# A change to a kernel

A Trainium2 kernel in raw Bass. Each change is traced through the code before it is run; then its result is given, and at the end why.

## The inputs

From the reference program:

~~~python
D_MODEL = 1024
BATCH = 1
SEQ = 512
DEPTH = 2
N_MIXERS = 2
N_A_LAYERS = (DEPTH + N_MIXERS - 1) // N_MIXERS
N_B_LAYERS = DEPTH // N_MIXERS
D_FF = 4 * D_MODEL
RMS_EPS = 1e-6
ROPE_THETA = 10000.0
N_MOD = 6
D_RNN = 1280
LRU_BLOCKS = 5
LRU_BLOCK = D_RNN // LRU_BLOCKS
CONV_WIDTH = 4
LRU_C = 8.0
N_HEADS = 16
HEAD_DIM = D_MODEL // N_HEADS
KV_DIM = HEAD_DIM
IDX_HEADS = 8
IDX_DIM = 64
TOPK_MAX = 256
Q_BLOCK = 128
B_WIDTHS = (N_HEADS * HEAD_DIM, KV_DIM, KV_DIM, IDX_HEADS * IDX_DIM, IDX_DIM, IDX_HEADS)
B_IN = sum(B_WIDTHS)
B_SPLITS = tuple(int(v) for v in np.cumsum(B_WIDTHS)[:-1])
GRID_W = 64
CTX_LEN = 256
NORM_EPS = 1e-6
GDN_HEADS = 8
GDN_DK = 64
GDN_DV = 64
GDN_CONV = 5
GDN_CHUNK = 64
GDN_QK_W = GDN_HEADS * GDN_DK
GDN_V_W = GDN_HEADS * GDN_DV
MLA_HEADS = 8
MLA_NOPE = 64
MLA_ROPE = 32
MLA_V = 64
MLA_Q_LORA = 256
MLA_KV_LORA = 128
NA_HEADS = 8
NA_DIM = 64
NA_WIN_H = 8
NA_WIN_W = 16
NA_W = NA_HEADS * NA_DIM
GQA_HEADS = 8
GQA_KV_HEADS = 2
def setup_inputs(seed=0):
    out = dict(first_inputs(seed))
    for name, value in second_inputs(seed + 1).items():
        if name != "x":
            out[name + "_2"] = value
    return out
def setup_inputs(seed=0):
    import zlib
    import numpy as np
    out = dict(_drawn_inputs(seed))
    spreads = {}
    factors = {'norm_mix_g': 3.137,
     'norm_ffn_g': 3.414,
     'a_conv_b': 3.861,
     'a_gate_r_b': 8.0,
     'a_gate_i_b': 8.0,
     'b_q_norm_g': 8.0,
     'b_k_norm_g': 8.0,
     'b_mod_2': 6.067,
     'g_pre_mix_2': 5.113,
     'g_post_mix_2': 7.026,
     'g_pre_ffn_2': 4.87,
     'g_post_ffn_2': 21.812,
     'gdn_a_log_2': 3.469,
     'gdn_out_norm_2': 8.0,
     'mla_q_norm_2': 8.0,
     'mla_w_q_up_2': 3.057,
     'mla_kv_norm_2': 8.0,
     'na_rpb_2': 64.0,
     'gqa_q_norm_2': 21.572,
     'gqa_k_norm_2': 8.0}
    for name, (base, spread) in spreads.items():
        noise = np.random.default_rng([zlib.crc32(name.encode()), seed]).standard_normal(out[name].shape)
        drawn = base * np.exp(spread * noise) if base else spread * noise
        out[name] = jnp.asarray(drawn.astype(out[name].dtype))
    for name, factor in factors.items():
        out[name] = (out[name] * factor).astype(out[name].dtype)
    return out
~~~

## The kernel

This version passes the check below. Parts that the changes do not touch are left out, as marked.

~~~python
from contextlib import ExitStack
import numpy as np
import concourse.bass as bass
from concourse import mybir
F32 = mybir.dt.float32
F32R = mybir.dt.float32r
ALU = mybir.AluOpType
ACT = mybir.ActivationFunctionType
AXX = mybir.AxisListType.X
S, C, ST = 512, 256, 768
NEG = -1.0e30
GONE = -3.0e38
PANEL = 32
NSLOT = 2
# ... lines 15 to 21 left out
E_IN = (16, 17, 20, 18, 0, 1, 19, 2, 3, 12, 4, 5, 13, 6, 7, 14, 8, 9, 10, 11, 15)
# ... lines 23 to 80 left out
CONSTS = {}
# ... lines 82 to 89 left out
PARAMS = {}
# ... lines 91 to 121 left out
    col = p % 64
# ... lines 123 to 147 left out
    def up(self, *events):
        self.n += self.step
        for ev in events:
            self.when[ev] = self.n
        return self.sem, self.step
    def now(self):
        return self.sem, self.n
# ... lines 155 to 160 left out
    def at(self, *event):
        for s in self.all:
            if event in s.when:
                return s.sem, s.when[event]
        assert Stage.counting, (self.name, event)
        return self.pe.sem, 0
# ... lines 167 to 172 left out
    def wait_ge(self, sem, value):
        if value > self.had.get(id(sem), 0):
            self.e.wait_ge(sem, value)
            self.had[id(sem)] = value
# ... lines 177 to 179 left out
        self.mm, self.tr = e.matmul, e.transpose
# ... lines 181 to 183 left out
        self.act, self.tables = e.activation, e.preload_act_table_set
# ... lines 185 to 187 left out
        self.tt, self.ts, self.cp, self.memset = e.tensor_tensor, e.tensor_scalar, e.tensor_copy, e.memset
# ... lines 189 to 191 left out
        self.stt, self.rec, self.red = e.scalar_tensor_tensor, e.reciprocal, e.tensor_reduce
# ... lines 193 to 199 left out
def col(x, w=128):
    return slice(x * w, (x + 1) * w)
# ... lines 202 to 240 left out
LOG_EXP = "natural_log_exp_and_others"
# ... lines 242 to 259 left out
    def done(self, name, k, m, n=1):
        i = self.where[name, k, m] + n - 1
        return [("panel", i // PANEL)] if self.final[i // PANEL, name in SPLIT] == i else []
class Modulation:
    count = 0
    def __init__(self, st, jobs, alloc_tiles, d_ada, sems, early=()):
        self.st, self.jobs, self.d_ada, self.sems, self.early = st, jobs, d_ada, sems, early
# ... lines 267 to 290 left out
        _, conds, bias, MOD = self.jobs[j]
# ... lines 292 to 306 left out
def program(nc, d_w, d_ada, d_const, d_rope, d_par, d_cond, d_rpb, d_x, d_ctx, d_out):
    with ExitStack() as es:
        with nc.sbuf_tensor("SB", [128, SBW], F32) as SB:
            pass
        PSB = es.enter_context(nc.psum_tensor("PSB", [128, 8 * 512], F32))
        pos = [0]
        def sem(name):
            return es.enter_context(nc.semaphore(name))
        def alloc(n):
            a = SB[:, pos[0]:pos[0] + n]
            pos[0] += n
            assert pos[0] <= SBW, pos[0]
            return a
        def tiles(n, w):
            a = alloc(n * w)
            return [a[:, i * w:(i + 1) * w] for i in range(n)]
        cst, parm = alloc(NCONST), alloc(NPARAM)
        K = {n: cst[:, o:o + w] for n, (o, w) in CONSTS.items()}
        Pm = {n: parm[:, o:o + w] for n, (o, w) in PARAMS.items()}
        ident, ones = K["ident"], K["ones"]
# ... lines 327 to 339 left out
        def small(n):
            a = SMALL[:, spos[0]:spos[0] + n]
            spos[0] += n
            assert spos[0] <= 380
            return a
        banks = [PSB[:, i * 512:(i + 1) * 512] for i in range(8)]
        arena0 = pos[0] = -(-pos[0] // 64) * 64
# ... lines 347 to 370 left out
        W = Weights(wslot, [sem(f"panel_landed{i}") for i in range(NSLOT)])
# ... lines 372 to 376 left out
        def rounded_tiles(name, n, w, at=None):
# ... lines 378 to 386 left out
        def stage(name, at=arena0):
# ... lines 388 to 391 left out
        def after(e, st):
            i = stages.index(st)
            if i:
                for s, n in stages[i - 1].ends():
                    e.wait_ge(s, n)
        LAT, BOTH = [(0, S)], [(0, S), (S, C)]
# ... lines 398 to 405 left out
        later_landed = sem("later_landed")
        assert LATER >= 3072
        def modulation(st, jobs, early=()):
            return Modulation(st, jobs, tiles, d_ada, ada_landed, early)
        def mod_jobs(i, cs, first=0, end=12):
            m = len(cs)
            MOD = MOD1[:, 48 * i:48 * i + 48] if i < 2 else MOD2[:, 96 * (i - 2):96 * (i - 2) + 96]
            bias = Pm["ada_b"][:, 48 * i:48 * i + 48] if i < 2 else Pm["mod_b"][:, 48 * (i - 2):48 * (i - 2) + 48]
# ... lines 414 to 426 left out
        def linear(e, st, g0, ring, name, mts, nkt, xs, chunks, ready, m=128, each=None, free=0):
            g = g0
            for i, mt in enumerate(mts):
                if each:
                    each(i)
                for k in range(nkt):
                    t, landed = W.tile(name, k, mt)
                    e.wait_ge(*landed)
                    for c, (lo, n) in enumerate(chunks):
# ... lines 436 to 439 left out
                        done = [("mm", g + c)] if k == nkt - 1 else []
# ... lines 441 to 464 left out
            def act(self, e, A, j):
                if j < self.groups:
                    p, t, (hf, hr, lr) = self.group(j)
                    e.wait_ge(*W.landed(p))
                    if j >= len(self.bufs):
                        e.wait_ge(*self.st.at("group_used", self.e0 + j - len(self.bufs)))
                    e.act(hr, t, ACT.Copy).then_inc(*A.up(("hi", self.e0 + j)))
# ... lines 472 to 513 left out
            def act(self, e, A, j):
                if j < self.groups:
                    p, t, (_, hr, _) = self.group(j)
                    e.wait_ge(*W.landed(p))
                    if j >= 3:
                        e.wait_ge(*self.st.at("group_used", j - 3 if j < 5 else j - 2))
                    e.act(hr, t, ACT.Copy).then_inc(*A.up(("hi", j)))
        def linear3(e, st, g0, ring, sp, name, mts, ks, xs, chunks, ready, each=None, free=0):
            g = g0
            for i, mt in enumerate(mts):
                if each:
                    each(i)
                for x, k in enumerate(ks):
# ... lines 527 to 538 left out
                    for c, (lo, n) in enumerate(chunks):
                        b = banks[ring[(g + c) % len(ring)]]
                        ins = e.mm(b[:, 0:n], wl, xh[:, lo:lo + n], False, last)
                        done = [("mm", g + c)] if last else []
# ... lines 543 to 548 left out
        def opening3(e, st, ring, sp, tiles_, nk, xs, chunks, ready, ks=range(16)):
# ... lines 550 to 567 left out
        def turn3(e, st, g0, ring, sp, name, mts, ks, xs, chunks, ready):
            for c, (lo, n) in enumerate(chunks):
                for x, k in enumerate(ks):
                    for w in ready(x, lo):
                        e.wait_ge(*w)
                    for i, mt in enumerate(mts):
# ... lines 574 to 584 left out
                        done = ([("mm", g)] if last else []) + (used if c == len(chunks) - 1 else [])
# ... lines 586 to 590 left out
        def inv_rms(e, A, r, lo, n, waits, key, count=1024.0):
# ... lines 592 to 607 left out
        def rglru(mod):
            st = stage("rglru")
            P, A, D, G = st.all
            H, SQ = tiles(8, S), tiles(2, S)
# ... lines 612 to 625 left out
            def sp(e):
# ... lines 627 to 647 left out
            def pe(e):
# ... lines 649 to 664 left out
                for f, name in gates:
                    for k in range(2):
# ... lines 667 to 671 left out
                        done = [("mm", g)] if k else []
# ... lines 673 to 827 left out
        def awake(e, count, at):
            for _ in range(count):
                e.mm(at, ident, ident)
# ... lines 831 to 836 left out
        def add_square(v, D, st, acc, t, mt, lo=0, n=S):
# ... lines 838 to 862 left out
        def ffn1(i, mod):
# ... lines 864 to 867 left out
            T = banks[4:7]
            R, acc = tiles(2, S), alloc(ST)
            SQ = R
# ... lines 871 to 882 left out
            def sp(e):
# ... lines 884 to 1008 left out
            def act(self, e, A, h):
                if h < self.n:
                    y = par(h % 2)
                    for w in self.ready(h):
                        e.wait_ge(*w)
                    if h >= 4:
                        e.wait_ge(*self.st.at("score", 2 * self.nqb * (h // 2 - 1) - 1))
                    e.act(self.slots(h)[0][1][y, :], self.queries(h)[y, :], ACT.Copy, scale=-1.0).then_inc(*A.up(("q_hi", h)))
# ... lines 1017 to 1026 left out
        class Attention:
# ... lines 1028 to 1038 left out
            def steps(self):
                n = len(self.items)
                for i in range(n + 5):
                    pair = (i - 5) // 2 if i >= 5 and i % 2 and i - 5 < n else None
                    done = None
                    if i >= 6 and i % 2 == 0:
                        p, _, b = self.items[i - 6]
                        done = next((k for k, (cp, _, end) in enumerate(self.chunks) if cp == p and end == b + 1), None)
# ... lines 1047 to 1097 left out
            def act(self, e, hook=None):
                st, A = self.st, self.st.act
                u = self.u0
                for i, s, _, t, _, done in self.steps():
                    if hook:
                        u = hook(i, u)
                    if done is not None:
                        p, b0, end = self.chunks[done]
                        n = (end - b0) * 128
                        e.wait_ge(*st.at("value", (p * self.nqb + end) - 1))
                        ahead = [] if self.rest else [("attended", done)]
                        e.act(self.out(p)[:, b0 * 128:b0 * 128 + n], self.obanks[done % len(self.obanks)][:, 0:n], ACT.Copy).then_inc(
                            *A.up(("out_hi", done), *ahead))
                    if t is not None:
                        nk = self.nkeys(self.items[t][2])
                        for lo in range(0, nk, 512):
                            n = min(512, nk - lo)
                            e.wait_ge(*st.at("transposed", u))
                            if t >= 3:
                                e.wait_ge(*st.at("value", (t - 3) // 2))
                            e.act(self.PT[t % 3][:, lo:lo + n], self.tbanks[u % 2][:, 0:n], ACT.Copy).then_inc(*A.up(("tbank", u), ("p_T", t)))
                            u += 1
                    if self.parts and s is not None and s % self.nqb == 0:
                        self.parts.act(e, A, s // self.nqb + 2)
                    if s is not None:
                        p, hh, b = self.items[s]
                        h, nk, ps = 2 * p + hh, self.nkeys(b), self.scores(s, self.nkeys(b))
                        mx, m2, s1, rc = self.scratch(s)
                        pb = self.SB_[s % 4]
                        n = self.mask(h, b)
                        e.wait_ge(*st.at("neg_max", s))
                        if s >= 4:
                            e.wait_ge(*st.at("p_read", s - 4))
                        if n is None:
                            e.act(pb[:, 0:nk], ps[:, 0:nk], ACT.Exp, bias=mx, scale=-1.0 if self.parts else 1.0, accum_out=s1).then_inc(
                                *A.up(("exp", s), ("score_read", s)))
                        else:
                            e.act(pb[:, 0:nk], pb[:, 0:nk], ACT.Exp, bias=mx, scale=-1.0, accum_out=s1).then_inc(*A.up(("exp", s)))
            def dve(self, v, hook=None):
                st, D = self.st, self.st.dve
                u = self.u0
                for i, s, x, t, _, done in self.steps():
# ... lines 1140 to 1143 left out
                    if s is not None:
                        p, hh, b = self.items[s]
                        h, nk, ps = 2 * p + hh, self.nkeys(b), self.scores(s, self.nkeys(b))
                        mx, m2, s1, rc = self.scratch(s)
# ... lines 1148 to 1176 left out
                    if x is not None:
                        mx, m2, s1, rc = self.scratch(x)
# ... lines 1179 to 1190 left out
        class HeadNorm:
# ... lines 1192 to 1195 left out
            def bank(self, i, c):
                u = self.uses.index((i, c))
                before = self.uses[u - len(self.hbanks)] if u >= len(self.hbanks) else None
                return self.hbanks[u % len(self.hbanks)], before
            def act_square(self, e, A, i, evacuated):
                st, sq = self.st, self.SQ[i % len(self.SQ)]
# ... lines 1202 to 1206 left out
            def pe(self, e, P, i):
                st, sq = self.st, self.SQ[i % len(self.SQ)]
                for c, (lo, n) in enumerate(self.chunks(i)):
                    b, before = self.bank(i, c)
# ... lines 1211 to 1214 left out
            def act(self, e, A, i):
                st, r = self.st, self.RST[i % len(self.RST)]
                if i >= len(self.RST):
                    e.wait_ge(*st.at("normed", i - len(self.RST)))
                for c, (lo, n) in enumerate(self.chunks(i)):
                    b, _ = self.bank(i, c)
                    e.wait_ge(*st.at("head_sum", i, c))
                    e.act(r[:, lo:lo + n], b[:, 0:n], ACT.Ln, scale=1.0 / self.count, bias=K["eps"]).then_inc(
                        *A.up(("head_ln", i, c)))
                    e.wait_ge(*A.now())
                    e.act(r[:, lo:lo + n], r[:, lo:lo + n], ACT.Exp, scale=-0.5).then_inc(*A.up(("head_rms", i, c)))
# ... lines 1226 to 1246 left out
            def act(self, e, A, i):
                st = self.st
                e.wait_ge(*st.at("turn", i))
                if i >= len(self.T):
                    e.wait_ge(*st.at("turned", i - len(self.T)))
                e.act(self.T[i % len(self.T)], self.b, ACT.Copy).then_inc(*A.up(("turn_sin", i)))
# ... lines 1253 to 1271 left out
        def squares_act(e, A, st, mt, x, acc, SQ, lo=0, n=S):
# ... lines 1273 to 1275 left out
        def dsa(mod):
# ... lines 1277 to 1289 left out
            HQ, HR, RT = tiles(3, S), tiles(2, S), tiles(2, S)
# ... lines 1291 to 1312 left out
            def sp(e):
# ... lines 1314 to 1558 left out
        class Post:
# ... lines 1560 to 1565 left out
            def pe(self, e, P):
# ... lines 1567 to 1570 left out
                for lo, n, _, w in self.todo:
                    e.wait_ge(*st.at("sq", 14 + w))
                    e.mm(self.pbanks[w][:, 0:n], ones, self.SQ[w][:, 0:n], False, True).then_inc(*P.up(("post_sum", w)))
                if self.more:
                    awake(e, 14, banks[6][:, 256:384])
                    for lo, n, xs, w in self.todo:
                        for f in range(8):
                            e.wait_ge(*st.at("post_square", w, f))
                            e.mm(rx(lo, n), ones, self.Y[f][:, lo:lo + n], f == 0, f == 7).then_inc(
                                *P.up(("next_sum", w)))
                    awake(e, 14, banks[0][:, 0:128])
            def act(self, e, A):
                st = self.st
                for lo, n, _, w in self.todo:
                    inv_rms(e, A, self.pbanks[w][:, 0:n], lo, n, [st.at("post_sum", w)], "post")
                if self.following:
                    for j in range(2):
                        ahead_act(e, self.following, j)
                if self.more:
                    for lo, n, xs, w in self.todo:
                        for f in range(8):
                            e.wait_ge(*st.at("added", w, f))
                            e.act(self.Y[f][:, lo:lo + n], xs[f], ACT.Square).then_inc(*A.up(("post_square", w, f)))
                        inv_rms(e, A, rx(lo, n), lo, n, [st.at("next_sum", w)], "next")
# ... lines 1595 to 1615 left out
        def even(m):
            st = stage("even")
            P, A, D, G = st.all
            QKV = tiles(12, ST)
            third = rounded_tiles("even_third", 1, GROUP * 128, -(-pos[0] // 64) * 64)[0]
            GT = tiles(4, ST)
            MIXb = SB[:, pos[0]:pos[0] + 8 * ST]
            H = pairs(8, ST)
            RAW = tiles(4, ST)
            AB = alloc(6 * 32)
# ... lines 1626 to 1632 stand in the diff
            HQ = tiles(3, ST)
            assert pos[0] <= xc0
            WS.append((XCR[:, 0:GROUP * 128].bitcast(F32), XCR[:, 0:GROUP * 128]))
            pos[0] = xc0 + GROUP * 128
            HR = tiles(1, ST)
            assert pos[0] <= x0 + 8 * ST
            pos[0] = after_weights
            HR += tiles(1, ST)
            hn = HeadNorm(st, lambda i: BOTH, banks[6:8], 1.0, lambda i: 0.125 if i < 4 else 1.0, QKV[0:8], HQ, HR)
            ABR = HQ[0][0:32, :]
            ring = (0, 1, 2, 3, 4, 5)
            GG, z, z2, mx, spx, GL, ea = alloc(96), alloc(96), alloc(96), alloc(96), alloc(96), alloc(96), alloc(16)
            PG, PB = z, z2
            assert pos[0] <= kept
            v3 = lambda a: a.rearrange("p (b c) -> p b c", b=6)
            spill_landed = sem("spill_landed")
            at = {mt: p for p, mt in enumerate(E_IN)}
            results = [mt for mt in E_IN if mt != 20]
# ... lines 1651 to 1657 stand in the diff
                e.load(spill, XREG).then_inc(spill_landed, 16)
                e.load(cst[:, 0:LATER], d_const[:, 0:LATER]).then_inc(later_landed, 16)
                for mt in E_IN:
                    panels(e, "e_in", 7, mt)
# ... lines 1662 to 1665 left out
            def pe(e):
                after(e, st)
                ready = lambda x, lo: [st.at("h", x if lo == 0 else 8 + x)]
                g = opening3(e, st, ring, hv, [("e_in", E_IN[0]), ("e_in", E_IN[1])], 8, H, BOTH, ready)
                for p, mt in enumerate(E_IN[2:], 2):
                    if p == 8:
# ... lines 1672 to 1677 stand in the diff
                        g = linear3(e, st, g, ring, hv, "e_in", [mt], range(8), H, BOTH, ready)
                    if mt == 18:
                        gate_columns_pe(e)
                    if mt == 0:
# ... lines 1682 to 1690 left out
            def gate_inputs_pe(e):
                for k in range(8):
# ... lines 1693 to 1695 left out
                    for c, (lo, n) in enumerate(BOTH):
# ... lines 1697 to 1700 left out
                        done = ([("ab_row", c)] if k == 7 else []) + (used if c else [])
                        if done:
                            ins.then_inc(*P.up(*done))
            def gate_columns_pe(e):
                e.wait_ge(*st.at("ab_read", 1))
                for b in range(6):
                    e.tr(banks[6][:, 32 * b:32 * b + 32], ABR[:, col(b)], ident[0:32, 0:32]).then_inc(*P.up(("ab_sum", b)))
            def gate_sums_pe(e):
                e.wait_ge(later_landed, 16)
# ... lines 1710 to 1713 left out
                e.mm(banks[7][:, 96:192], ones, GG).then_inc(*P.up(("g_sums",)))
            def act(e):
# ... lines 1716 to 1720 left out
                for p, mt in enumerate(E_IN):
                    if p == 2:
                        e.wait_ge(*st.at("h", 15))
                        e.wait_ge(spill_landed, 16)
                    if mt == 20:
                        for c, (lo, n) in enumerate(BOTH):
                            e.wait_ge(*st.at("ab_row", c))
                            e.act(ABR[:, lo:lo + n], banks[6 + c][0:32, 0:n], ACT.Copy).then_inc(*A.up(("ab_read", c)))
                        hv.act(e, A, p + 3)
                        continue
                    for c, (lo, n) in enumerate(BOTH):
# ... lines 1732 to 1734 left out
                        if mt >= 16:
                            e.act(RAW[mt - 16][:, lo:lo + n], ps, ACT.Copy).then_inc(*A.up(("bank", g)))
                        elif mt >= 12:
                            e.act(GT[mt - 12][:, lo:lo + n], ps, ACT.Tanh, scale=0.5).then_inc(*A.up(("gate_tanh", 2 * mt + c)))
                        else:
# ... lines 1740 to 1743 left out
                            e.act(PADS[mt % 2][:, off:off + n], ps, ACT.Copy).then_inc(*A.up(("bank", g), ("padded", 2 * mt + c)))
                    hv.act(e, A, p + 3)
                    if mt < 12:
                        e.wait_ge(*st.at("taps"))
                        for c, (lo, n) in enumerate(BOTH):
                            off = 518 if c else 2
                            e.wait_ge(*st.at("padded", 2 * mt + c))
                            e.act(QKV[mt][:, lo:lo + n], PADS[mt % 2][:, off - 2:off - 2 + n], ACT.Copy, scale=cw[:, mt:mt + 1]).then_inc(
                                *A.up(("first_tap", 2 * mt + c)))
                    if mt == 18:
                        e.wait_ge(*st.at("ab_sum", 5))
                        e.act(AB, banks[6][:, 0:192], ACT.Copy).then_inc(*A.up(("ab",)))
                        e.wait_ge(*A.now())
                        e.act(v3(B), v3(AB)[:, :, 16:32], ACT.Tanh, scale=0.5).then_inc(*A.up(("beta_tanh",)))
                        e.act(ea, Pm["alog"], ACT.Exp).then_inc(*A.up(("ea",)))
                        e.wait_ge(*st.at("minus_abs"))
                        e.act(z, z, ACT.Exp).then_inc(*A.up(("exp_minus_abs",)))
                    if mt == 0:
                        e.wait_ge(*st.at("g_sums"))
                        e.act(NG, banks[7][:, 0:96], ACT.Copy, scale=-1.0).then_inc(*A.up(("ng",)))
                        e.act(EG, banks[7][:, 0:96], ACT.Exp).then_inc(*A.up(("eg",)))
                        e.act(GL, banks[7][:, 96:192], ACT.Exp).then_inc(*A.up(("g_gl",)))
                    if mt == 19:
                        e.wait_ge(*st.at("g_ft"))
                        e.act(FT, FT, ACT.Exp).then_inc(*A.up(("ft",)))
                        for i in range(2):
                            e.wait_ge(*st.at("rows_T", 1))
                            e.act(ROWS[:, i * 128:(i + 1) * 128], banks[7][0:96, 192 + 128 * i:320 + 128 * i], ACT.Copy,
                                  scale=(-1.0, 1.0)[i]).then_inc(*A.up(("rows", i)))
# ... lines 1773 to 1778 stand in the diff
                            x = QKV[mt][:, lo:lo + n]
                            e.wait_ge(*st.at("conv", 2 * mt + c))
                            e.act(PADS[mt % 2][:, off:off + n], x, ACT.Tanh).then_inc(*A.up(("silu_tanh", 2 * mt + c)))
                    if mt < 8:
                        hn.act_square(e, A, mt, lambda c: st.at("silu", 2 * mt + c))
            def dve(v):
                pre = Pm["gpm"][:, 0:8]
                v.stt(gl, m[1][0], 1.0, pre, ALU.add, ALU.mult).then_inc(*D.up())
                v.stt(gc, m[1][1], 1.0, pre, ALU.add, ALU.mult).then_inc(*D.up())
                v.wait_ge(*D.now())
                after(v, st)
# ... lines 1790 to 1797 stand in the diff
                        hn.dve(v, D, normed_at[p])
                    if mt >= 16:
                        continue
                    for c, (lo, n) in enumerate(BOTH):
                        g = first_of[mt] + c
                        ps = banks[ring[g % 6]][:, 0:n]
                        if mt >= 12:
                            x = GT[mt - 12][:, lo:lo + n]
# ... lines 1806 to 1808 left out
                        pd, off, x = PADS[mt % 2], 518 if c else 2, QKV[mt][:, lo:lo + n]
                        w = lambda j: cw[:, j * 12 + mt:j * 12 + mt + 1]
# ... lines 1811 to 1814 left out
                    if p in normed_at and mt < 12:
                        hn.dve(v, D, normed_at[p])
                    for c, (lo, n) in enumerate(BOTH if mt < 12 else ()):
                        g, pd, off, x = 2 * mt + c, PADS[mt % 2], 518 if c else 2, QKV[mt][:, lo:lo + n]
# ... lines 1819 to 1822 left out
            def decays_dve(v):
                v.wait_ge(*st.at("ab"))
                v.tt(v3(spx), v3(AB)[:, :, 0:16], Pm["dtb"].unsqueeze(1).broadcast_to([128, 6, 16]), ALU.add).then_inc(*D.up())
# ... lines 1826 to 1831 left out
                v.ts(B, B, 0.5, 0.5, ALU.mult, ALU.add).then_inc(*D.up())
# ... lines 1833 to 1845 left out
            def pool(e):
# ... lines 1847 to 1851 left out
                e.wait_ge(*st.at("h", 15))
                e.wait_ge(spill_landed, 16)
                for x, pd in enumerate(PADS):
                    for y, lo in enumerate((0, 514, 516, 774)):
# ... lines 1856 to 1871 stand in the diff
                  for y in range(2)]
            RT = tiles(2, S)
            att = Attention(st, 4, 6,
                            lambda h, b, l, n: [(QK[(h // 2) % 2][h % 2][0][0:96, col(b)],
                                                 QK[(h // 2) % 2][h % 2][1][0:96, (0 if b < 4 else S) + l:(0 if b < 4 else S) + l + n])],
                            lambda h, b, j: VT[(0 if b < 4 else 4) + j][:, h * 64:h * 64 + 64],
                            lambda b: ST if b < 4 else C, lambda h, b: None,
                            lambda p: OUT[p], lambda h: [st.at("q", h, 1), st.at("k", h, 1), st.at("q_turned", h), st.at("k_pe", 3)],
# ... lines 1880 to 1885 stand in the diff
                after(e, st)
                panels(e, "kvv", 0, 0)
                for h in range(8):
# ... lines 1889 to 1891 left out
                gdn_front["sp"](e)
            def project_pe(e, h, u):
# ... lines 1894 to 1897 left out
                for k in range(2):
                    t, landed = W.tile("qup", k, h)
                    e.wait_ge(*landed)
                    for c, (lo, n) in enumerate(BOTH):
                        done = [("transposed", u + c)] if k else []
                        e.mm(tb[(u + c) % 2][0:96, 0:n], t[:, 0:96], QD[k][:, lo:lo + n], k == 0, k == 1).then_inc(
                            *P.up(*done, *(W.done("qup", k, h) if c else [])))
                u += 2
                t, landed = W.tile("kvk", 0, h)
                e.wait_ge(*landed)
                for c, (lo, n) in enumerate(BOTH):
                    e.wait_ge(*st.at("tbank", u + c - 2))
                    e.mm(tb[(u + c) % 2][0:64, 0:n], t[:, 0:64], KVD[:, lo:lo + n]).then_inc(
# ... lines 1911 to 1914 left out
                e.mm(tb[u % 2][0:96, 0:S], K["rot32"][0:96, 0:96], qh[0:96, 0:S]).then_inc(*P.up(("transposed", u), ("q_turn", h)))
                return u + 1
            def project_act(e, h, u):
                qh, kh = QK[h // 2 % 2][h % 2]
                for dst, rows, key in ((qh, 96, "q"), (kh, 64, "k")):
                    for c, (lo, n) in enumerate(BOTH):
                        e.wait_ge(*st.at("transposed", u))
                        if h >= 4 and key == "q" and c == 0:
                            e.wait_ge(*st.at("score", 12 * (h // 2 - 1) - 1))
                        e.act(dst[0:rows, lo:lo + n], tb[u % 2][0:rows, 0:n], ACT.Copy).then_inc(*A.up(("tbank", u), (key, h, c)))
                        u += 1
                return u + 1
            def project_dve(v, h, u):
# ... lines 1928 to 1930 left out
                v.tt(RT[h % 2][64:96, :], tb[(u + 4) % 2][64:96, 0:S], K["sinM"][64:96, :], ALU.mult).then_inc(
                    *D.up(("tbank", u + 4), ("q_sin", h)))
                return u + 5
            def project_pool(e, h):
                q = QK[h // 2 % 2][h % 2][0][64:96, 0:S]
                e.wait_ge(*st.at("q_turn", h))
                e.tt(q, q, K["cosM"][64:96, :], ALU.mult).then_inc(*G.up())
# ... lines 1938 to 1940 left out
            project_at = {4: 2, 8: 3, 16: 4, 20: 5, 24: 6, 28: 7}
            def hooked(project, front):
                def hook(i, u):
# ... lines 1944 to 1993 stand in the diff
                att.act(e, hooked(lambda h, x: project_act(e, h, x), lambda i: gdn_front["act"](e, i)))
            def dve(v):
                v.wait_ge(later_landed, 16)
                after(v, st)
# ... lines 1998 to 2011 stand in the diff
                    u = project_dve(v, h, u)
                att.dve(v, hooked(lambda h, x: project_dve(v, h, x), lambda i: gdn_front["dve"](v, i)))
            def pool(e):
                e.wait_ge(later_landed, 16)
                after(e, st)
                e.wait_ge(spill_landed, 16)
                k = KPE[64:96, 0:S]
                e.wait_ge(*st.at("k_turn"))
                e.tt(k, k, K["cosM"][64:96, :], ALU.mult).then_inc(*G.up())
                e.wait_ge(*G.now())
                e.wait_ge(*st.at("k_sin"))
                e.tt(k, k, RT[0][64:96, :], ALU.add).then_inc(*G.up())
                e.wait_ge(*G.now())
# ... lines 2025 to 2035 stand in the diff
                def later_heads(i):
                    if i in project_at:
                        e.wait_ge(*G.now())
# ... lines 2039 to 2042 left out
            return sp, pe, act, dve, pool
        def gdn(QKV, qkv0, GT, Ob, at):
            st = stage("gdn", at)
            P, A, D, G = st.all
            QT, KT, VT_ = QKV[0:4], QKV[4:8], QKV[8:12]
            O = [Ob[:, b * 512:(b + 1) * 512] for b in range(6)]
            KB, KB1, DECAY = alloc(512), alloc(512), tiles(2, 1024)
# ... lines 2050 to 2118 left out
            SQ = [dec(10)[:, 0:512], dec(10)[:, 512:1024], KB, KB1]
            squares = {5: SQ[0], 4: SQ[1], 2: SQ[2], 1: SQ[3], 3: SQ[0], 0: SQ[1]}
            rms = rms_at
# ... lines 2122 to 2124 left out
            def free(e, *key):
                before = order.get(uses[key] - 8)
# ... lines 2127 to 2156 left out
            def sp(e):
# ... lines 2158 to 2447 left out
            def dve(v):
# ... lines 2449 to 2491 left out
                def normed(b):
# ... lines 2493 to 2637 left out
        def even_out(m, QKV, MIXb, at, spill_landed):
# ... lines 2639 to 2650 left out
            def sp(e):
# ... lines 2652 to 2662 left out
            def act(e):
                after(e, st)
                for x in range(8):
                    if x < 2:
                        hv.act(e, A, x)
                    e.act(MIX[x][1], mixed[x], ACT.Copy).then_inc(*A.up(("mixed_hi", x)))
                hv.act(e, A, 2)
                for mt in range(8):
                    for c, (lo, n) in enumerate(BOTH):
                        g = 2 * mt + c
                        y = Y[mt][:, lo:lo + n]
                        e.wait_ge(*st.at("mm", g))
                        e.act(y, banks[ring[g % 6]][:, 0:n], ACT.Copy).then_inc(*A.up(("bank", g)))
                        if c:
                            hv.act(e, A, mt + 3)
                        e.wait_ge(*st.at("bank", g))
                        squares2_act(e, A, st, mt, c, lo, n, y, acc, SQ)
                post.act(e, A)
# ... lines 2681 to 2697 left out
        def ffn2(i, m, both):
# ... lines 2699 to 2706 left out
            T = tiles(3, S)
            acc, SQ = alloc(wdt), tiles(2, S)
            gl, gc = small(8), small(8)
# ... lines 2710 to 2715 left out
            def sp(e):
# ... lines 2717 to 2735 left out
            def act(e):
                after(e, st)
                at = dict(j=3)
                hv.act(e, A, 2)
                norm_halves_act(e, A, st, S, H, 0, m[3][0], banks[4:6], 0)
                if both:
                    norm_halves_act(e, A, st, C, H, S, m[3][1], banks[4:6], 8)
                g = u = 0
                for first, end in FF2:
                    for mt in range(first, end):
                        hv.act_ahead(e, A, at, names[0], range(8), mt)
                        hv.act_ahead(e, A, at, names[1], range(8), mt)
                        for c, (lo, n) in enumerate(chunks):
                            x = T[u % 3][:, 0:n]
                            e.wait_ge(*st.at("mm", g + c))
                            e.wait_ge(*(st.at("hid", u - 3) if u >= 3 else st.at("h", 15 if both else 7)))
                            e.act(x, banks[ring[(g + c) % 8]][:, 0:n], ACT.Tanh, scale=0.5).then_inc(*A.up(("gate_tanh", u)))
                            e.wait_ge(*st.at("hidden", u))
                            if first and mt == first and c == 0:
                                e.wait_ge(*st.at("mm", g - 1))
                            e.act(HID[mt - first][1][:, lo:lo + n], x, ACT.Copy).then_inc(*A.up(("hid_hi", u)))
                            u += 1
                        g += 2 * nc_
                    for mt in range(8):
                        hv.act_ahead(e, A, at, names[2], range(first, end), mt)
                        for c, (lo, n) in enumerate(chunks):
                            y = Y[mt][:, lo:lo + n]
                            if first == 0:
                                e.wait_ge(*st.at("mm", g))
                                e.act(y, banks[ring[g % 8]][:, 0:n], ACT.Copy).then_inc(*A.up(("bank", g), ("y0", mt, c)))
                            if first == final:
                                e.wait_ge(*st.at("bank", g))
                                squares2_act(e, A, st, mt, c, lo, n, y, acc, SQ)
                            g += 1
                e.tables(LOG_EXP)
                post.act(e, A)
# ... lines 2772 to 2814 left out
        def odd(m):
# ... lines 2816 to 2830 left out
            SQ, RST, TR = tiles(1, ST), tiles(1, ST), tiles(2, S)
            pos[0] = values_at + 6 * 512
            mark = pos[0]
# ... lines 2834 to 2840 left out
            gl, gc, g8 = small(8), small(8), small(1)
# ... lines 2842 to 2856 left out
            def sp(e):
# ... lines 2858 to 2866 left out
            def neighbour_values_pe(e, k):
# ... lines 2868 to 2870 left out
                for b in range(6):
# ... lines 2872 to 2877 left out
                    done = ([("values", b)] if k == 7 else []) + (used if b == 5 else [])
# ... lines 2879 to 2985 left out
            def pool(e):
# ... lines 2987 to 3005 left out
                for x in range(2):
                    hi, low = GKP[2 * x], GKP[2 * x + 1]
# ... lines 3008 to 3014 left out
        def odd_attention(OUT, QP, parts, NKP, NV, GKP, GV, mark):
# ... lines 3016 to 3036 left out
            def sp(e):
# ... lines 3038 to 3050 left out
            def act(e):
                after(e, st)
                def weights(i, u):
                    if 44 <= i < 50 and i % 2 == 0:
                        e.wait_ge(*st.at("neg_max", 31))
                        ahead_act(e, "o_out", (i - 44) // 2)
                    return u
                att.act(e, weights)
# ... lines 3059 to 3061 left out
            def pool(e):
# ... lines 3063 to 3069 left out
                def bias(h):
                    t3 = TB[h % 4].rearrange("p (e k) -> p e k", k=64)
                    e.wait_ge(rpb_landed[h % 4], 16 * (h // 4 + 1))
                    e.tt(t3, K["namask"].unsqueeze(1).broadcast_to([128, 14, 64]), t3, ALU.subtract).then_inc(*G.up(("bias", h)))
# ... lines 3074 to 3083 left out
        def odd_out(m, OUT, Y, keys_at, bias_at):
# ... lines 3085 to 3092 left out
            def sp(e):
# ... lines 3094 to 3100 left out
            def act(e):
                after(e, st)
                for mt in range(8):
                    e.wait_ge(*st.at("mm", mt))
                    e.act(Y[mt], banks[ring[mt % 6]], ACT.Copy).then_inc(*A.up(("bank", mt)))
                    hv.act(e, A, mt + 3)
                    e.wait_ge(*st.at("bank", mt))
                    squares2_act(e, A, st, mt, 0, 0, S, Y[mt], acc, SQ)
                post.act(e, A)
# ... lines 3110 to 3116 left out
                for j in range(3, 8):
                    hv.pool(e, G, j)
                post.pool(e, G)
            return sp, pe, act, dve, pool
# ... lines 3121 to 3129 stand in the diff
        programs += [odd_in, odd_att, odd_out(m2[1], OUT, Y, keys_at, bias_at), ffn2(1, m2[1], False)]
        def sync_program(e):
            for sp, _, _, _, _ in programs:
                sp(e)
# ... lines 3134 to 3137 left out
        def tensor_program(e):
            for _, pe, _, _, _ in programs:
                pe(e)
        def scalar_program(e):
            for _, _, act, _, _ in programs:
                act(e)
        def vector_program(e):
            for _, _, _, dve, _ in programs:
                dve(e)
        def gpsimd_program(e):
            for _, _, _, _, pool in programs:
# ... lines 3149 to 3154 left out
        W.fetched = 0
        for st in stages:
# ... lines 3157 to 3179 left out
    up, kv = a["mla_w_q_up_2"][0], a["mla_w_kv_up_2"][0].reshape(128, 8, 128)
# ... lines 3181 to 3236 left out
        for col in range(64):
# ... lines 3238 to 3261 left out
~~~

## The check

Each version is built for the chip and then run in the instruction-level simulator with its race detector on. The run must end, and the outputs must be finite and agree with the reference within bounds. A version can fail by a data race, a semaphore race, a deadlock, NaN or inf, wrong values, a read of memory that it has not written, or a refusal by the build. The simulator fills memory that was never written with NaN and refuses most reads of bytes that still belong to an earlier tile.

## Change 1, to the kernel above

~~~diff
--- before.py
+++ after.py
@@ -1626,7 +1626,7 @@
             mark = pos[0]
             WS = [rounded_tiles(f"even_weights{j}", 1, GROUP * 128, -(-pos[0] // 64) * 64 + j * GROUP * 128)[0] for j in range(2)]
             pos[0] = -(-pos[0] // 64) * 64 + 2 * GROUP * 128
-            cw, gl, gc = small(60), small(8), small(8)
+            cw, gl, gc, gq = small(60), small(8), small(8), small(2)
             hv = next_weights["even"] = FirstThird(st, [t for t in W.plan if t and t[0] == "e_in"], WS, third)
             after_weights, pos[0] = pos[0], x0
             PADS = tiles(2, 776)
@@ -1651,7 +1651,41 @@
             first_of = {mt: 2 * x for x, mt in enumerate(results)}
             turn = {i: max(8, at[i] + 3) + (i == 1) for i in range(8)}
             normed_at = {turn[i]: i for i in range(8)}
-            assert len(normed_at) == 8 and min(normed_at) == 8
+            assert len(normed_at) == 8 and min(normed_at) == 8 and max(normed_at) == 17
+            latent = {"stage": st, "key": lambda: st.at("bank", first_of[19]),
+                      "banks": [st_g for st_g in range(2 * len(results) - 6, 2 * len(results))]}
+            def latent_squares_act(e):
+                e.wait_ge(*st.at("head_sum", 7))
+                for c, (lo, n) in enumerate(BOTH):
+                    for j in range(3):
+                        e.wait_ge(*st.at("bank", first_of[16 + j] + c))
+                        e.act(HQ[j][:, lo:lo + n], RAW[j][:, lo:lo + n], ACT.Square).then_inc(*A.up(("latent_square", c, j)))
+            def latent_sums_pe(e, c):
+                lo, n = BOTH[c]
+                for j in range(3):
+                    which, before = (0, ("head_ln", 7, 0)) if j < 2 else (1, ("head_ln", 7, 1))
+                    e.wait_ge(*(st.at("latent_ln", 0, which) if c else st.at(*before)))
+                    e.wait_ge(*st.at("latent_square", c, j))
+                    e.mm(banks[6 + which][:, 0:n], ones, HQ[j][:, lo:lo + n], j != 1, j != 0).then_inc(*P.up(("latent_sum", c, which)))
+            def latent_rms_act(e, c):
+                lo, n = BOTH[c]
+                e.tables(LOG_EXP)
+                for which in (1, 0):
+                    e.wait_ge(*st.at("normed", 6 + which))
+                    e.wait_ge(*st.at("latent_sum", c, which))
+                    e.act(HR[which][:, lo:lo + n], banks[6 + which][:, 0:n], ACT.Ln, scale=1.0 / (256.0, 128.0)[which],
+                          bias=K["eps"]).then_inc(*A.up(("latent_ln", c, which)))
+                for which in (1, 0):
+                    e.wait_ge(*st.at("latent_ln", c, which))
+                    e.act(HR[which][:, lo:lo + n], HR[which][:, lo:lo + n], ACT.Exp, scale=-0.5).then_inc(
+                        *A.up(("latent_rms", c, which)))
+            def latent_normed_dve(v, c):
+                lo, n = BOTH[c]
+                for which, j in ((1, 2), (0, 0), (0, 1)):
+                    x = RAW[j][:, lo:lo + n]
+                    v.wait_ge(*st.at("latent_rms", c, which))
+                    v.stt(x, x, Pm["mkn"] if which else gq[:, j:j + 1], HR[which][:, lo:lo + n], ALU.mult, ALU.mult).then_inc(
+                        *D.up(("latent_normed", c, which)))
             def sp(e):
                 panels(e, "e_in", 0, E_IN[0])
                 after(e, st)
@@ -1672,6 +1706,8 @@
                         e.wait_ge(*st.at("rows", 1))
                     if p in normed_at:
                         hn.pe(e, P, normed_at[p])
+                    if p >= 19:
+                        latent_sums_pe(e, p - 19)
                     if mt == 20:
                         gate_inputs_pe(e)
                     else:
@@ -1773,6 +1809,10 @@
                     if p + 1 in normed_at:
                         e.tables(LOG_EXP)
                         hn.act(e, A, normed_at[p + 1])
+                    if p == 17:
+                        latent_squares_act(e)
+                    if p in (18, 19):
+                        latent_rms_act(e, p - 18)
                     if mt < 12:
                         for c, (lo, n) in enumerate(BOTH):
                             off = 518 if c else 2
@@ -1790,8 +1830,13 @@
                 norm_halves_dve(v, D, st, X, S, H, 0, gl, m[0][0], banks[4:6], 0, None)
                 norm_halves_dve(v, D, st, XC, C, H, S, gc, m[0][1], banks[4:6], 8, None)
                 v.ts(cw, Pm["gconv"], 0.5, None, ALU.mult).then_inc(*D.up(("taps",)))
+                v.ts(gq, Pm["mqn"], 96.0 ** -0.5, None, ALU.mult).then_inc(*D.up())
                 v.wait_ge(*D.now())
                 for p, mt in enumerate(E_IN):
+                    if p == 19:
+                        latent_normed_dve(v, 0)
+                    if p == 20:
+                        latent_normed_dve(v, 1)
                     if mt == 18:
                         decays_dve(v)
                     if p in normed_at and mt >= 12:
@@ -1856,16 +1901,15 @@
                         e.memset(pd[:, lo:lo + 2], 0.0).then_inc(*G.up(("pad", 4 * x + y)))
                 for j in range(5, hv.groups):
                     hv.pool(e, G, j)
-            return (sp, pe, act, dve, pool), (QKV, GT, MIXb, RAW, AB, mark, spill_landed)
+            return (sp, pe, act, dve, pool), (QKV, GT, MIXb, RAW, AB, mark, spill_landed, latent)
         gdn_front = {}
-        def mla(QKV, GT, MIXb, RAW, AB, mark, spill_landed):
+        def mla(QKV, GT, MIXb, RAW, AB, mark, spill_landed, latent):
             st = stage("mla", mark)
             P, A, D, G = st.all
             QD, KVD, KPE = RAW[0:2], RAW[2], RAW[3]
             OUT = [MIXb[:, (4 + f) * ST:(5 + f) * ST] for f in range(4)]
             VT = [MIXb[:, b * 512:(b + 1) * 512] for b in range(6)]
             behind, pos[0] = pos[0], mark - 6 * 32 - 4 * ST - 8 * ST
-            T, rq, rk = tiles(3, S), alloc(ST), alloc(ST)
             probabilities = tiles(4, ST)
             pos[0] = behind
             QK = [[(XREG[:, a:a + ST], XREG[:, a + ST:a + 2 * ST]) for a in (4 * ST * y, 4 * ST * y + 2 * ST)]
@@ -1880,6 +1924,7 @@
                             u0=10, probabilities=probabilities)
             assert pos[0] <= kept
             tb = att.tbanks
+            vbanks = [banks[x % 6] for x in latent["banks"]]
             def first_out(tile_):
                 return min(NSLOT, W.where["e_out", 0, 0] // PANEL + 1 - W.where[tile_] // PANEL)
             def sp(e):
@@ -1944,50 +1989,34 @@
                     front(i)
                     return project(project_at[i], u) if i in project_at else u
                 return hook
+            even_at = latent["stage"].at
             def pe(e):
-                after(e, st)
-                e.wait_ge(spill_landed, 16)
-                for c, (lo, n) in enumerate(BOTH):
-                    for j in range(2):
-                        e.wait_ge(*st.at("sq", c, j))
-                        e.mm(banks[2 * c][:, 0:n], ones, T[j][:, 0:n], j == 0, j == 1).then_inc(*P.up(("q_sum", c)))
-                    e.wait_ge(*st.at("sq", c, 2))
-                    e.mm(banks[2 * c + 1][:, 0:n], ones, T[2][:, 0:n]).then_inc(*P.up(("kv_sum", c)))
+                e.wait_ge(later_landed, 16)
+                e.wait_ge(*latent["key"]())
+                e.wait_ge(*even_at("latent_ln", 1, 1))
                 e.mm(banks[7][0:96, :], K["rot32"][0:96, 0:96], KPE[0:96, 0:S]).then_inc(*P.up(("k_turn",)))
                 t, landed = W.tile("kvv", 0, 0, 4)
-                awake(e, 14, banks[6][:, 0:128])
                 e.wait_ge(*landed)
                 for b in range(6):
-                    e.wait_ge(*st.at("kv_normed", 0 if b < 4 else 1))
-                    if b < 4:
-                        e.wait_ge(*st.at("rms", (b + 0) // 2, b % 2))
-                    e.mm(banks[b], KVD[:, col(b)], t).then_inc(*P.up(("v_sum", b), *(W.done("kvv", 0, 0, 4) if b == 5 else [])))
-                for x in range(6):
+                    e.wait_ge(*even_at("bank", latent["banks"][b]))
+                    e.wait_ge(*even_at("latent_normed", 0 if b < 4 else 1, 1))
+                    e.mm(vbanks[b], KVD[:, col(b)], t).then_inc(*P.up(("v_sum", b), *(W.done("kvv", 0, 0, 4) if b == 5 else [])))
+                after(e, st)
+                for x in range(2):
                     e.wait_ge(*st.at("v", x))
-                e.wait_ge(*st.at("k_pe", 3))
-                e.wait_ge(*st.at("q_normed", 3))
+                e.wait_ge(*even_at("latent_normed", 1, 0))
                 u = 0
                 for h in range(2):
                     u = project_pe(e, h, u)
+                e.wait_ge(*st.at("v", 5))
                 att.pe(e, hooked(lambda h, x: project_pe(e, h, x), lambda i: gdn_front["pe"](e, i)))
             def act(e):
                 e.tables(LOG_EXP)
                 after(e, st)
                 e.wait_ge(spill_landed, 16)
-                for c, (lo, n) in enumerate(BOTH):
-                    for j, x in enumerate((QD[0], QD[1], KVD)):
-                        if c:
-                            e.wait_ge(*(st.at("q_sum", 0) if j < 2 else st.at("kv_sum", 0)))
-                        e.act(T[j][:, 0:n], x[:, lo:lo + n], ACT.Square).then_inc(*A.up(("sq", c, j)))
-                for c, (lo, n) in enumerate(BOTH):
-                    for j, (r, count, name) in enumerate(((rq, 256.0, "q_sum"), (rk, 128.0, "kv_sum"))):
-                        e.wait_ge(*st.at(name, c))
-                        e.act(r[:, lo:lo + n], banks[2 * c + j][:, 0:n], ACT.Ln, scale=1.0 / count, bias=K["eps"]).then_inc(*A.up())
-                        e.wait_ge(*A.now())
-                        e.act(r[:, lo:lo + n], r[:, lo:lo + n], ACT.Exp, scale=-0.5).then_inc(*A.up(("rms", c, j)))
                 for b in range(6):
                     e.wait_ge(*st.at("v_sum", b))
-                    e.act(VT[b], banks[b], ACT.Copy).then_inc(*A.up(("v", b)))
+                    e.act(VT[b], vbanks[b], ACT.Copy).then_inc(*A.up(("v", b)))
                 u = 0
                 for h in range(2):
                     u = project_act(e, h, u)
@@ -1998,14 +2027,6 @@
                 v.wait_ge(spill_landed, 16)
                 v.wait_ge(*st.at("k_turn"))
                 v.tt(RT[0][64:96, :], banks[7][64:96, :], K["sinM"][64:96, :], ALU.mult).then_inc(*D.up(("k_sin",)))
-                for c, (lo, n) in enumerate(BOTH):
-                    v.wait_ge(*st.at("rms", c, 0))
-                    for j in range(2):
-                        x = QD[j][:, lo:lo + n]
-                        v.stt(x, x, Pm["mqn"][:, j:j + 1], rq[:, lo:lo + n], ALU.mult, ALU.mult).then_inc(*D.up(("q_scaled", 2 * c + j)))
-                    x = KVD[:, lo:lo + n]
-                    v.wait_ge(*st.at("rms", c, 1))
-                    v.stt(x, x, Pm["mkn"], rk[:, lo:lo + n], ALU.mult, ALU.mult).then_inc(*D.up(("kv_normed", c)))
                 u = 0
                 v.wait_ge(*st.at("k_pe", 3))
                 for h in range(2):
@@ -2025,11 +2046,6 @@
                 for y in range(2):
                     for hh in range(2):
                         e.cp(QK[y][hh][1][64:96, :], KPE[64:96, :]).then_inc(*G.up(("k_pe", 2 * y + hh)))
-                e.wait_ge(*G.now())
-                for j in range(4):
-                    x = QD[j % 2][:, 0:S] if j < 2 else QD[j % 2][:, S:ST]
-                    e.wait_ge(*st.at("q_scaled", j))
-                    e.ts(x, x, 96.0 ** -0.5, None, ALU.mult).then_inc(*G.up(("q_normed", j)))
                 e.wait_ge(*G.now())
                 for h in range(2):
                     project_pool(e, h)
@@ -3121,9 +3137,9 @@
         m2 = [[(part(MOD2[:, 96 * i:96 * i + 96], s, 2, 0), part(MOD2[:, 96 * i:96 * i + 96], s, 2, 1))
                for s in range(6)] for i in range(2)]
         programs = [rglru(MOD1[:, 0:48]), ffn1(0, MOD1[:, 0:48]), dsa(MOD1[:, 48:96]), ffn1(1, MOD1[:, 48:96])]
-        even_in, (QKV, GT, MIXb, RAW, AB, mark, spill_landed) = even(m2[0])
+        even_in, (QKV, GT, MIXb, RAW, AB, mark, spill_landed, latent) = even(m2[0])
         low = mark - 6 * 32 - 4 * ST - 8 * ST
-        programs += [even_in, mla(QKV, GT, MIXb, RAW, AB, mark, spill_landed), gdn(QKV, arena0, GT, MIXb[:, 0:4 * ST], low),
+        programs += [even_in, mla(QKV, GT, MIXb, RAW, AB, mark, spill_landed, latent), gdn(QKV, arena0, GT, MIXb[:, 0:4 * ST], low),
                      even_out(m2[0], QKV, MIXb, low, spill_landed), ffn2(0, m2[0], True)]
         odd_in, (OUT, QP, parts, NKP, NV, GKP, GV, mark, Y, keys_at) = odd(m2[1])
         odd_att, bias_at = odd_attention(OUT, QP, parts, NKP, NV, GKP, GV, mark)
~~~

### Trace

1. Hunks in the diff's order.
- `small(2)` adds `gq`.
- The `normed_at` assertion gains `max == 17`. `latent` holds stage, key and the last six mm numbers. Four helpers are added on RAW, HQ, HR and banks 6 and 7.
- `pe` calls sums at p 19 and 20.
- `act` squares at p 17, rms at 18 and 19.
- `dve` computes `gq`, and normalises at p 19 and 20.
- `mla` drops `T, rq, rk`, so `probabilities` moves down by 3072 columns.
- `vbanks` replaces `banks[b]`.
- `mla.pe` puts `k_turn` and `v_sum` before `after`, and drops the `spill_landed`, `k_pe` and `q_normed` waits there.
- `mla.act`, `dve` and `pool` lose the norm work. The last hunk passes `latent` on.

2. Numbers. E_IN has 21 entries and `results` 20. `turn` gives 8, 9, 10, 11, 13, 14, 16, 17 for heads 0 to 7: distinct, minimum 8, maximum 17, so the assertion holds. `first_of`: 16→0, 17→2, 18→4, 19→10, 10→34, 11→36, 15→38. `latent["banks"]` is 34..39, so `vbanks` are banks 4, 5, 0, 1, 2, 3.

3. Squares. Can HQ still be read by PE when ACT overwrites it at p 17? Heads 5, 6, 7 use HQ[2], HQ[0], HQ[1]. `e.wait_ge(*st.at("head_sum", 7))` orders all earlier sums, since the Trainium skill's TensorE page says matmuls complete in program order. The key has two fields, while `HeadNorm.act` asks for `("head_sum", i, c)`. The lines of `HeadNorm.pe` that raise it are left out, so whether a bare key exists is not shown. The source RAW[j] is waited for through `("bank", first_of[16 + j] + c)`, which ACT raises on the copy into RAW[mt - 16]. HQ is full width ST, so both chunks fit.

4. Sums. Bank 6 last held head (7,0) and bank 7 head (7,1): 16 uses over two banks give u % 2 = c. The waits `head_ln 7,0` and `7,1` match `which` 0 and 1; c = 1 waits for `latent_ln` of c = 0. Flags `j != 1, j != 0` give j0 (True, False), j1 (False, True), j2 (True, True): start and stop are right. `banks[6]` and `[7]` are different banks, so the first-matmul clear described on the Trainium skill's PSUM page does not cross groups. The key `latent_sum, c, 0` is raised twice, and the later count overwrites the earlier.

5. Rms. HR[0] last served head 6 and HR[1] head 7; `st.at("normed", 6 + which)` matches. Ln precedes Exp with a `latent_ln` wait between. Count 256 for which 0 and 128 for which 1, as in the removed block. `tables(LOG_EXP)` precedes Ln.

6. Deadlock? ACT p 18 waits for PE's sums at the start of p 19. PE there needs `head_ln 7` (ACT p 16), squares (ACT p 17) and its own p 18 matmuls, whose banks 28, 29 are freed at p 15. `normed 7` comes from DVE p 17 before its final wait, and DVE's conv needs first taps that ACT issued earlier at p 17. DVE p 19 needs `latent_rms 0` from ACT p 18. ACT p 19 needs PE's start of p 20, which needs `latent_ln 0` from ACT p 18. DVE p 19's conv needs first taps issued before the rms at p 19; `silu_tanh` follows. DVE p 20 needs ACT p 19. No cycle.

7. DVE normalising. `stt` in place on RAW[j] with `gq[:, j:j+1]` or `Pm["mkn"]`. `gq` is written before `v.wait_ge(*D.now())`. Earlier readers of RAW are ACT squares, ordered ahead by `latent_rms` on the same ACT counter. Folding 96^-0.5 into `gq` replaces pool's multiply: x·mqn·96^-0.5·r is the same value. The `small` total is partly unseen and grows by two columns.

8. `mla.pe` before `after`. `k_turn` writes bank 7; its last reader is `latent_ln 1,1`, waited. KPE[:, 0:512] is chunk 0 of mt 19, `bank 10`, waited. `v_sum b` waits for bank events 34..39. Events 34 to 37 come from ACT copies; 38 and 39 belong to mt 15, where the DVE release sits in left-out lines but is the release the ring itself needs. KVD columns for b 0..3 lie in chunk 0 and 4, 5 in chunk 1, each with `latent_normed(c, 1)`. The kvv panel is loaded at the latest after `after(e, st)` in `sp`; that needs only even's ends, already issued ahead on every engine, so `landed` arrives.

9. ACT writes VT only after its own `after`, so MIXb, which overlays H, is no longer read. PE dropped `spill_landed`, yet it reads QK in XREG only after ACT or pool wrote it, and those still wait.

10. Project start. PE waits for v 0 and 1, which frees banks 4 and 5. Does `tb` lie there? The lines of Attention that set its banks are left out. If `tb` held bank 7, `k_sin` would be unprotected, since the `k_pe 3` wait went. With 768-column scores taking two banks each, 0..3 for scores, 4 and 5 for `tb` and 6, 7 for outputs fits the waits; this is not printed. Outputs follow scores, whose ready list has `("k_pe", 3)`, and `v 5` precedes `att.pe`. QD is covered by `latent_normed(1, 0)`, the last DVE step of that group. DVE still waits for `k_pe 3` before reusing RT[0].

11. Moved `probabilities`. T, rq, rk took 3·512 + 2·768 = 3072 columns from `low`, then probabilities 3072 more. Now probabilities begin at `low`. `gdn` also allocates from `low`: KB 512, KB1 512, DECAY 2048, exactly 3072. `gdn_front` runs inside the attention hooks. If a front step writes KB, KB1 or DECAY before the last `p_read`, that is a race on the new place, where formerly T lay dead. The printed use of those buffers, `SQ` and `squares` over the six blocks of O, looks like the output norm, and the front's bodies and waits are left out. Nothing printed shows a front write there. The place is otherwise legal: even's H was there, and ACT's `after` orders its first write.

12. Weighing. Every printed new access in even and at the head of mla closes. Open by omission are the probabilities' overlap with gdn's first 3072 columns (B), the `("head_sum", 7)` key (H) and the `tb` banks (B). The riskiest visible access is `v_sum` ahead of `after`, closed by `e.wait_ge(*even_at("bank", latent["banks"][b]))`. The forecast is a pass, with a data race as the main alternative.

Verdict before the run: it passes the check (chance of passing: 57 in 100).

### Result

The version failed with a data race.

~~~text
RaceCondition: Single-core race (core 0)
WRITE(SB) without proper synchronization with prior op READ(SB) which is PE instruction #5899, but this WRITE is only synchronized with PE instructions through #5894. The current op is SDMA packets on HWDGE queue of SP (qSPDynamicHW) engines 0,1,2,3,4,5,6,7,8,9,10,11,12,13,14,15 (#178 on engine 0).
Prior Instruction I-11385 :  PE Matmult out=[dt.float32@PSB_set+2304:[[4096, 128], [1, 128]]] in=[dt.float32@SB_set+3328:[[53000, 128], [1, 128]], dt.float32@SB_set+39936:[[53000, 128], [1, 128]]] start_tensor_calc=True stop_tensor_calc=True is_transpose=True tile_size=(128, 128) tile_position=(0, 0)  update:S[mla_pe]++1
Current Instruction I-388 :  SP DMACopy out=[dt.float32@SB_set+39936:[[53000, 128], [1, 1024]]] in=[dt.float32@gate_rows_set+11264:[[0, 128], [1, 1024]]] queue=qSPDynamicHW mode=Copy oob_is_err=True cce_op=AluOpType.bypass single_packet=False ant_dge_precooked=True  update:S[decay_in1]+=16
~~~

## Trying a fix

Step 11 names this overlap. The DMA on `decay_in1` writes columns 39936 to 40959; PE #5899 is a transpose still reading 39936, likely `probabilities[1]`, block 2. SP is synchronized only through #5894. Dropping `T, rq, rk` moved `probabilities` onto gdn's KB, KB1 and DECAY, and the former place is disjoint from these.

~~~diff
--- before.py
+++ after.py
@@ -1910,5 +1910,5 @@
             OUT = [MIXb[:, (4 + f) * ST:(5 + f) * ST] for f in range(4)]
             VT = [MIXb[:, b * 512:(b + 1) * 512] for b in range(6)]
-            behind, pos[0] = pos[0], mark - 6 * 32 - 4 * ST - 8 * ST
+            behind, pos[0] = pos[0], mark - 6 * 32 - 4 * ST - 4 * ST
             probabilities = tiles(4, ST)
             pos[0] = behind
~~~

`probabilities` again takes `low` + 3072 to `low` + 6144, ending where RAW begins, and KB, KB1 and DECAY end at `low` + 3072. That is the placement of the passing kernel, so no space total grows. The message puts the transpose output in bank 4, which supports the traced `tb` banks. What remains is a second fault later in the run, hidden by this one; the printed waits appear to close it. Chance of passing: 85 in 100.

The patched version passed the check.

The run bears out the overlap as the cause. It does not confirm the reading `probabilities[1]`, block 2, which the try marks as likely, and the patched version was not run on a chip. The patch cures the fault by placement and adds no wait. It gives up only the move of `probabilities` down into the columns that `T, rq, rk` freed. The patch rests partly on left-out lines: the body of `gdn_front["sp"]` and the line that issues the load on `decay_in1` are not printed. That the load fills one of the `DECAY` tiles is read from its semaphore, its width of 1024 columns and its address.

## Why change 1 failed

Two uses of the same columns, at least one of them a write, need either an order between them or separate places. `mla`'s SP program ends with `gdn_front["sp"](e)`, so loads of the `gdn` stage can run while attention still reads its probabilities, and no wait held this load behind that read. Before the change the place of `T, rq, rk` kept the two apart. A chip could be harmed: the Trainium skill's architecture page calls unsynchronised access to the same memory a real hazard, and here the DMA could replace probabilities before they are transposed.

The trace in hindsight. Step 11 reached the right place and set it aside. After its count it wrote "Nothing printed shows a front write there". It considered only front steps inside the attention hooks and the `SQ` use of the buffers as the output norm. It did not visit `gdn_front["sp"](e)` in `mla`'s `sp`, which shows that SP runs part of `gdn` during `mla`. The equality of 3072 columns removed and 3072 claimed was the sign that the deleted tiles had kept attention clear of these buffers. Step 12 listed the overlap, yet still forecast a pass.

The other two doubts, the bare key `("head_sum", 7)` and the banks of `tb`, stand unchanged in the patched version, which passed.

To carry over. When a change deletes scratch tiles ahead of another allocation, compute where the later tiles land and which other stage allocates from the same base. If that stage has a front part running early, as `gdn_front["sp"](e)` does here, treat its buffers as live at the same time unless a wait orders the two uses.
